# Re-ordering of the last-head schedule on the tensor, scalar and vector engines: early output-projection tiles interleaved with the final delta-rule and attention heads

A Trainium2 kernel in raw Bass, reviewed for correctness before it was run.

## The reference

~~~python
import math
import jax
import jax.numpy as jnp
from jax import lax
import numpy as np
D_MODEL = 2048
BATCH = 1
SEQ = 256
DEPTH = 2
N_META = 16
CHUNK = 64
Q_BLOCK = 128
NORM_EPS = 1e-6
A_HEADS = 8
A_HEAD_DIM = 128
A_Q_RANK = 512
A_KV_RANK = 256
IDX_HEADS = 16
IDX_DIM = 64
TOPK_MAX = 256
TOPK_FRAC = 4
B_HEADS = 8
B_HEAD_DIM = 128
CONV_K = 4
C_HEADS = 8
C_QK_DIM = 256
C_V_DIM = 512
ROT_BASE = 10000.0
D_FF = -(-8 * D_MODEL // (3 * 256)) * 256
A_WIDTH = A_HEADS * A_HEAD_DIM
B_WIDTH = B_HEADS * B_HEAD_DIM
HY_IN_SIZES = (A_Q_RANK, A_KV_RANK, IDX_DIM, IDX_HEADS, 3 * B_WIDTH, B_WIDTH, B_HEADS, B_HEADS)
HY_IN_COLS = sum(HY_IN_SIZES)
C_QK_WIDTH = C_HEADS * C_QK_DIM
C_V_WIDTH = C_HEADS * C_V_DIM
RET_IN_SIZES = (C_QK_WIDTH, C_QK_WIDTH, C_V_WIDTH, C_V_WIDTH)
RET_IN_COLS = sum(RET_IN_SIZES)
N_EVEN = (DEPTH + 1) // 2
N_ODD = DEPTH // 2
kernel_name = 'hybrid_dsa_gdn_retention_trunk'
def _split(x, sizes):
    out, start = [], 0
    for s in sizes:
        out.append(x[..., start:start + s])
        start += s
    return out
def _rms(x):
    xf = x.astype(jnp.float32)
    return xf * lax.rsqrt(jnp.mean(xf * xf, axis=-1, keepdims=True) + NORM_EPS)
def rmsnorm(x, gain):
    return (_rms(x) * gain.astype(jnp.float32)).astype(x.dtype)
def l2norm(x):
    xf = x.astype(jnp.float32)
    return (xf * lax.rsqrt(jnp.sum(xf * xf, axis=-1, keepdims=True) + NORM_EPS)).astype(x.dtype)
def _to_chunks(a):
    front = (-N_META) % CHUNK
    a = jnp.pad(a, [(0, 0), (front, 0)] + [(0, 0)] * (a.ndim - 2))
    b, tp = a.shape[:2]
    a = a.reshape((b, tp // CHUNK, CHUNK) + a.shape[2:])
    return jnp.moveaxis(a, 3, 1)
def _from_chunks(a, t):
    b, h, n, c, d = a.shape
    a = a.reshape(b, h, n * c, d)[:, :, n * c - t:]
    return jnp.moveaxis(a, 1, 2)
def _causal_conv(x, w):
    c = x.shape[-1]
    return lax.conv_general_dilated(
        x, w.reshape(CONV_K, 1, c).astype(x.dtype), window_strides=(1,),
        padding=[(CONV_K - 1, 0)], dimension_numbers=('NWC', 'WIO', 'NWC'),
        feature_group_count=c)
def _rotate_pairs(x, pos):
    d = x.shape[-1]
    inv = 1.0 / (ROT_BASE ** jnp.linspace(0.0, 1.0, d // 2, dtype=jnp.float32))
    ang = pos.astype(jnp.float32)[:, None] * inv[None, :]
    cos, sin = jnp.cos(ang)[:, None, :], jnp.sin(ang)[:, None, :]
    x1 = x[..., 0::2].astype(jnp.float32)
    x2 = x[..., 1::2].astype(jnp.float32)
    y = jnp.stack([x1 * cos - x2 * sin, x1 * sin + x2 * cos], axis=-1)
    return y.reshape(x.shape).astype(x.dtype)
def dsa_attention(c_q, c_kv, k_idx_raw, w_idx_raw, q_norm, w_uq, w_qidx, kv_norm, w_ukv,
                  kidx_norm, n_ctx):
    b, t, _ = c_q.shape
    cq = rmsnorm(c_q, q_norm)
    q = (cq @ w_uq).reshape(b, t, A_HEADS, A_HEAD_DIM)
    q_idx = (cq @ w_qidx).reshape(b, t, IDX_HEADS, IDX_DIM)
    kv = (rmsnorm(c_kv, kv_norm) @ w_ukv).reshape(b, t, A_HEADS, 2 * A_HEAD_DIM)
    k, v = kv[..., :A_HEAD_DIM], kv[..., A_HEAD_DIM:]
    k_idx = rmsnorm(k_idx_raw, kidx_norm).astype(jnp.float32)
    w_idx = w_idx_raw.astype(jnp.float32) * (IDX_HEADS * IDX_DIM) ** -0.5
    top_k = min(TOPK_MAX, n_ctx // TOPK_FRAC)
    scale = A_HEAD_DIM ** -0.5
    n_blk = -(-t // Q_BLOCK)
    pad = n_blk * Q_BLOCK - t
    key_pos = jnp.arange(t)
    def blocks(a):
        a = jnp.pad(a, [(0, 0), (0, pad)] + [(0, 0)] * (a.ndim - 2))
        return jnp.moveaxis(a.reshape((b, n_blk, Q_BLOCK) + a.shape[2:]), 1, 0)
    def one_block(args):
        blk, q_b, qi_b, wi_b = args
        q_pos = blk * Q_BLOCK + jnp.arange(Q_BLOCK)
        causal = key_pos[None, :] <= q_pos[:, None]
        dots = jax.nn.relu(jnp.einsum('bqhd,bsd->bqhs', qi_b.astype(jnp.float32), k_idx))
        score = jnp.einsum('bqh,bqhs->bqs', wi_b, dots)
        score = jnp.where(causal[None], score, -jnp.inf)
        _, sel = lax.top_k(score, top_k)
        valid = sel <= q_pos[None, :, None]
        k_sel = jax.vmap(lambda kk, ii: kk[ii])(k, sel)
        v_sel = jax.vmap(lambda vv, ii: vv[ii])(v, sel)
        logits = jnp.einsum('bqhd,bqkhd->bqhk', q_b, k_sel).astype(jnp.float32) * scale
        logits = jnp.where(valid[:, :, None, :], logits, -jnp.inf)
        p = jax.nn.softmax(logits, axis=-1).astype(v.dtype)
        return jnp.einsum('bqhk,bqkhd->bqhd', p, v_sel)
    out = lax.map(one_block, (jnp.arange(n_blk), blocks(q), blocks(q_idx), blocks(w_idx)))
    out = jnp.moveaxis(out, 0, 1).reshape(b, n_blk * Q_BLOCK, A_WIDTH)
    return out[:, :t]
def _chunk_gated_delta(q, k, v, beta, g):
    f32 = jnp.float32
    t = q.shape[1]
    qc, kc, vc = (_to_chunks(a.astype(f32)) for a in (q, k, v))
    bc = _to_chunks(beta[..., None])[..., 0]
    gcum = jnp.cumsum(_to_chunks(g[..., None])[..., 0], axis=-1)
    lower = jnp.tril(jnp.ones((CHUNK, CHUNK), bool))
    strict = jnp.tril(jnp.ones((CHUNK, CHUNK), bool), -1)
    decay = jnp.exp(jnp.where(lower, gcum[..., :, None] - gcum[..., None, :], -jnp.inf))
    kb = kc * bc[..., None]
    a_mat = jnp.where(strict, jnp.einsum('bhnid,bhnjd->bhnij', kb, kc) * decay, 0.0)
    eye = jnp.eye(CHUNK, dtype=f32)
    t_mat = lax.linalg.triangular_solve(eye + a_mat, jnp.broadcast_to(eye, a_mat.shape),
                                        left_side=True, lower=True, unit_diagonal=True)
    u = t_mat @ (vc * bc[..., None])
    w = t_mat @ (kb * jnp.exp(gcum)[..., None])
    qk = jnp.einsum('bhnid,bhnjd->bhnij', qc, kc) * decay
    qg = qc * jnp.exp(gcum)[..., None]
    kd = kc * jnp.exp(gcum[..., -1:] - gcum)[..., None]
    g_last = jnp.exp(gcum[..., -1])
    def step(state, xs):
        u_i, w_i, qg_i, qk_i, kd_i, gl_i = xs
        v_new = u_i - w_i @ state
        o_i = qg_i @ state + qk_i @ v_new
        state = state * gl_i[..., None, None] + jnp.swapaxes(kd_i, -1, -2) @ v_new
        return state, o_i
    b, h = qc.shape[:2]
    state0 = jnp.zeros((b, h, B_HEAD_DIM, B_HEAD_DIM), f32)
    xs = tuple(jnp.moveaxis(a, 2, 0) for a in (u, w, qg, qk, kd, g_last))
    _, o = lax.scan(step, state0, xs)
    return _from_chunks(jnp.moveaxis(o, 0, 2), t)
def gated_deltanet(qkv, z, beta_raw, a_raw, conv_w, a_log, dt_bias, o_norm):
    b, t, _ = qkv.shape
    f32 = jnp.float32
    qkv = jax.nn.silu(_causal_conv(qkv, conv_w))
    q, k, v = _split(qkv, (B_WIDTH, B_WIDTH, B_WIDTH))
    shp = (b, t, B_HEADS, B_HEAD_DIM)
    q = l2norm(q.reshape(shp)) * B_HEAD_DIM ** -0.5
    k = l2norm(k.reshape(shp))
    v = v.reshape(shp)
    beta = jax.nn.sigmoid(beta_raw.astype(f32))
    g = -jnp.exp(a_log.astype(f32)) * jax.nn.softplus(a_raw.astype(f32) + dt_bias.astype(f32))
    o = _chunk_gated_delta(q, k, v, beta, g)
    o = rmsnorm(o, o_norm) * jax.nn.silu(z.reshape(shp).astype(f32))
    return o.reshape(b, t, B_WIDTH).astype(qkv.dtype)
def _chunk_retention(q, k, v):
    f32 = jnp.float32
    t = q.shape[1]
    qc, kc, vc = (_to_chunks(a.astype(f32)) for a in (q, k, v))
    log_gamma = jnp.log(1.0 - 2.0 ** (-5.0 - jnp.arange(C_HEADS, dtype=f32)))
    pos = jnp.arange(CHUNK, dtype=f32)
    rel = pos[:, None] - pos[None, :]
    dmask = jnp.where(rel >= 0, jnp.exp(jnp.maximum(rel, 0.0)[None] * log_gamma[:, None, None]), 0.0)
    scores = jnp.einsum('bhnid,bhnjd->bhnij', qc, kc) * dmask[None, :, None]
    o_intra = scores @ vc
    q_decay = jnp.exp((pos + 1.0)[None, :] * log_gamma[:, None])
    k_decay = jnp.exp((CHUNK - 1.0 - pos)[None, :] * log_gamma[:, None])
    chunk_decay = jnp.exp(CHUNK * log_gamma)
    qd = qc * q_decay[None, :, None, :, None]
    kd = kc * k_decay[None, :, None, :, None]
    def step(r, xs):
        qd_i, kd_i, v_i = xs
        o_i = qd_i @ r
        r = r * chunk_decay[None, :, None, None] + jnp.swapaxes(kd_i, -1, -2) @ v_i
        return r, o_i
    b, h = qc.shape[:2]
    r0 = jnp.zeros((b, h, C_QK_DIM, C_V_DIM), f32)
    _, o_inter = lax.scan(step, r0, tuple(jnp.moveaxis(a, 2, 0) for a in (qd, kd, vc)))
    return _from_chunks(o_intra + jnp.moveaxis(o_inter, 0, 2), t)
def hybrid_mixer(h, w_in, q_norm, w_uq, w_qidx, kv_norm, w_ukv, kidx_norm,
                 conv_w, a_log, dt_bias, o_norm, w_out, n_ctx):
    c_q, c_kv, k_idx, w_idx, qkv, z, beta_raw, a_raw = _split(h @ w_in, HY_IN_SIZES)
    o_a = dsa_attention(c_q, c_kv, k_idx, w_idx, q_norm, w_uq, w_qidx, kv_norm, w_ukv,
                        kidx_norm, n_ctx)
    o_b = gated_deltanet(qkv, z, beta_raw, a_raw, conv_w, a_log, dt_bias, o_norm)
    return jnp.concatenate([o_a, o_b], axis=-1) @ w_out
def retention_mixer(h, w_in, w_out):
    b, t, _ = h.shape
    q, k, v, gate = _split(h @ w_in, RET_IN_SIZES)
    pos = jnp.arange(t)
    q = _rotate_pairs(q.reshape(b, t, C_HEADS, C_QK_DIM), pos)
    k = _rotate_pairs(k.reshape(b, t, C_HEADS, C_QK_DIM), pos) * C_QK_DIM ** -0.5
    o = _chunk_retention(q, k, v.reshape(b, t, C_HEADS, C_V_DIM))
    o = _rms(o).astype(h.dtype).reshape(b, t, C_V_WIDTH)
    return (jax.nn.silu(gate) * o) @ w_out
def swiglu(h, w_gate, w_up, w_down):
    return (jax.nn.silu(h @ w_gate) * (h @ w_up)) @ w_down
def setup_inputs(seed: int = 0) -> dict:
    key = jax.random.key(seed)
    keys = iter(jax.random.split(key, 32))
    f32 = jnp.float32
    def normal(shape, scale):
        return jax.random.normal(next(keys), shape, f32) * scale
    def gain(shape):
        return 1.0 + normal(shape, 0.02)
    ne, no = N_EVEN, N_ODD
    a_log = jnp.log(jax.random.uniform(next(keys), (ne, B_HEADS), f32, 1.0, 16.0))
    dt = jnp.exp(jax.random.uniform(next(keys), (ne, B_HEADS), f32,
                                    math.log(1e-3), math.log(1e-1)))
    return {
        'x': normal((BATCH, SEQ, D_MODEL), 1.0),
        'meta_tokens': normal((N_META, D_MODEL), 1.0),
        'mix_norm_pre': gain((DEPTH, D_MODEL)),
        'mix_norm_post': gain((DEPTH, D_MODEL)),
        'ffn_norm_pre': gain((DEPTH, D_MODEL)),
        'ffn_norm_post': gain((DEPTH, D_MODEL)),
        'hy_w_in': normal((ne, D_MODEL, HY_IN_COLS), D_MODEL ** -0.5),
        'dsa_q_norm': gain((ne, A_Q_RANK)),
        'dsa_w_uq': normal((ne, A_Q_RANK, A_WIDTH), A_Q_RANK ** -0.5),
        'dsa_w_qidx': normal((ne, A_Q_RANK, IDX_HEADS * IDX_DIM), A_Q_RANK ** -0.5),
        'dsa_kv_norm': gain((ne, A_KV_RANK)),
        'dsa_w_ukv': normal((ne, A_KV_RANK, 2 * A_WIDTH), A_KV_RANK ** -0.5),
        'dsa_kidx_norm': gain((ne, IDX_DIM)),
        'gdn_conv_w': normal((ne, CONV_K, 3 * B_WIDTH), CONV_K ** -0.5),
        'gdn_a_log': a_log,
        'gdn_dt_bias': dt + jnp.log(-jnp.expm1(-dt)),
        'gdn_o_norm': gain((ne, B_HEAD_DIM)),
        'hy_w_out': normal((ne, A_WIDTH + B_WIDTH, D_MODEL), (A_WIDTH + B_WIDTH) ** -0.5),
        'ret_w_in': normal((no, D_MODEL, RET_IN_COLS), D_MODEL ** -0.5),
        'ret_w_out': normal((no, C_V_WIDTH, D_MODEL), C_V_WIDTH ** -0.5),
        'ffn_w_gate': normal((DEPTH, D_MODEL, D_FF), D_MODEL ** -0.5),
        'ffn_w_up': normal((DEPTH, D_MODEL, D_FF), D_MODEL ** -0.5),
        'ffn_w_down': normal((DEPTH, D_FF, D_MODEL), D_FF ** -0.5),
    }
def reference(x, meta_tokens, mix_norm_pre, mix_norm_post, ffn_norm_pre, ffn_norm_post,
              hy_w_in, dsa_q_norm, dsa_w_uq, dsa_w_qidx, dsa_kv_norm, dsa_w_ukv, dsa_kidx_norm,
              gdn_conv_w, gdn_a_log, gdn_dt_bias, gdn_o_norm, hy_w_out,
              ret_w_in, ret_w_out, ffn_w_gate, ffn_w_up, ffn_w_down):
    b, seq, _ = x.shape
    meta = jnp.broadcast_to(meta_tokens[None].astype(x.dtype), (b, N_META, D_MODEL))
    h = jnp.concatenate([meta, x], axis=1)
    for layer in range(DEPTH):
        i = layer // 2
        u = rmsnorm(h, mix_norm_pre[layer])
        if layer % 2 == 0:
            u = hybrid_mixer(u, hy_w_in[i], dsa_q_norm[i], dsa_w_uq[i], dsa_w_qidx[i],
                             dsa_kv_norm[i], dsa_w_ukv[i], dsa_kidx_norm[i], gdn_conv_w[i],
                             gdn_a_log[i], gdn_dt_bias[i], gdn_o_norm[i], hy_w_out[i], seq)
        else:
            u = retention_mixer(u, ret_w_in[i], ret_w_out[i])
        h = h + rmsnorm(u, mix_norm_post[layer])
        u = swiglu(rmsnorm(h, ffn_norm_pre[layer]), ffn_w_gate[layer], ffn_w_up[layer],
                   ffn_w_down[layer])
        h = h + rmsnorm(u, ffn_norm_post[layer])
    return h[:, N_META:]
_drawn_inputs = setup_inputs
def setup_inputs(seed=0):
    import zlib
    import numpy as np
    out = dict(_drawn_inputs(seed))
    spreads = {}
    factors = {'ffn_norm_post': 2.968, 'dsa_kv_norm': 4.69, 'gdn_o_norm': 8.0}
    for name, (base, spread) in spreads.items():
        noise = np.random.default_rng([zlib.crc32(name.encode()), seed]).standard_normal(out[name].shape)
        drawn = base * np.exp(spread * noise) if base else spread * noise
        out[name] = jnp.asarray(drawn.astype(out[name].dtype))
    for name, factor in factors.items():
        out[name] = (out[name] * factor).astype(out[name].dtype)
    return out
~~~

## The kernel before

This version passed the check below.

Parts that the change does not touch are left out, as marked.

~~~python
from contextlib import ExitStack
import numpy as np
import concourse.bass as bass
from concourse import mybir
F32 = mybir.dt.float32
F32R = mybir.dt.float32r
ACT = mybir.ActivationFunctionType
ALU = mybir.AluOpType
AX = mybir.AxisListType
P = 128
D = 2048
META = 16
SEQ = 256
T = META + SEQ
KC = D // P
DFF = 5632
HEADS = 8
EPS = 1e-6
BLK = [(0, 128), (128, 128), (256, 16)]
ROW = [(0, 128), (128, 256), (384, 272)]
ROWS_W = 656
TOPK = 64
IDX_HEADS = 16
IDX_DIM = 64
CH = 91
NCH = 3
LP = CH * NCH
LEVELS = 7
WHOLE = 5
HALF = DFF // P // 2
SUB = HALF // 2
QB = [(0, 91), (91, 91), (182, 90)]
QROW = [(0, 91), (91, 182), (273, 272)]
KROW = [(0, 0, 272), (272, 91, 181), (453, 182, 90)]
RROW = [(0, 0, 256), (256, 112, 144)]
R_TAIL = T - 32
REL_W = 400 + 4 * 16
MASKED = -1.0e30
NONCAUSAL = -3.0e38
TAKEN = -3.4e38
TAKEN_EDGE = -3.3e38
# ... lines 42 to 54 left out
LAG = 3
INDEX_Q = (12, 24, 12)
# ... lines 57 to 61 left out
N_DOTS = FULL1 + IDX_HEADS
INDEX_AT = {(1, 0): (0, 1)}
# ... lines 64 to 67 left out
TOP_AT = {(1, 9 + m): [(0, m)] for m in range(TOPK // 8 - 1)}
# ... lines 69 to 77 left out
EARLY_K = [0, 1, 2, 3, 4, 8, 9, 10, 11, 12, 13, 14]
LATE_K = [5, 6, 7, 15]
EARLY_W = len(EARLY_K) * P
# ... lines 81 to 97 left out
LAST_AT, SLOT_FREE = last_table()
# ... lines 99 to 103 left out
def trunk(nc, a, out):
    ctx = ExitStack()
    st = stage_table()
    with ctx:
        def sb(name, shape, dt=F32, c=ctx):
            return c.enter_context(nc.sbuf_tensor(name, shape, dt))
        def sem(name):
            return ctx.enter_context(nc.semaphore(name))
# ... lines 112 to 226 left out
        ps = ctx.enter_context(nc.psum_tensor("ps", [P, 8, 512], F32))
# ... lines 228 to 254 left out
        LA = Steps(sem("lat_act"), "squared rooted hi_q hi_kv beta_exp exp ln a_exp decayed")
        LP_ = Steps(sem("lat_pe"), "summed index_w columns")
        LV = Steps(sem("lat_dve"), "pairs recip norm_q norm_kv lo shifted dt max abs one packed softplus nea decay "
# ... lines 258 to 262 left out
        TV = Steps(sem("top_dve"), " ".join(f"m{i} r{i}" for i in range(TOPK // 8)) + " chosen")
# ... lines 264 to 267 left out
        CV = Steps(sem("conv_dve"), "t00 t01 t02 t03 t10 t11 t12 t13 t20 t21 t22 t23")
        CA = Steps(sem("conv_act"), "silu0 silu1 silu2 gate")
        DP = Steps(sem("dsa_pe"), "logits vturned turned attended")
        DV = Steps(sem("dsa_dve"), "scored maxed recips y_lo")
        DA = Steps(sem("dsa_act"), "vt exped probs values turned y_hi")
        GP = Steps(sem("gdn_pe"), "spread scores turned tm0 "
                   + " ".join(f"y{i} z{i} t{i}" for i in range(1, WHOLE))
                   + " y5 z5 zt5 y6 zt6 w v0 k0 v1 k1 v2 o2")
        GA = Steps(sem("gdn_act"), "ln rnorm decayed decmat tm0 "
                   + " ".join(f"y{i} tt{i}" for i in range(1, WHOLE)) + " y5 y6 w vn0 vn1 vn2")
        GV = Steps(sem("gdn_dve"), "select kq kb arg masked mats at0 tt0 rows "
# ... lines 279 to 283 left out
        GG = Steps(sem("gdn_pool"), " ".join(f"lev{i}" for i in range(1, WHOLE)))
        FP = Steps(sem("gate_pe"), "osum")
        FA = Steps(sem("gate_act"), "o ln rnorm y_hi")
        FV = Steps(sem("gate_dve"), "om0 om1 y_lo")
        RP = Steps(sem("ret_pe"), "vt0 vt1 vt2 vt3 scores o osum")
        RV = Steps(sem("ret_dve"), "s s2 recip gr y y_lo")
        RA = Steps(sem("ret_act"), "dmask vr0 vr1 k_tail vr2 vr3 g0 g1 osq g2 rooted g3 y_hi")
        RG = Steps(sem("ret_pool"), "q k pair sum")
# ... lines 292 to 302 left out
        FFN_W = SUB * P
        FULL = 16 * P
        HALF_W = 8 * P
# ... lines 306 to 383 left out
        FROM = [0, 0, 0, 0, 0, META, META, META]
# ... lines 385 to 390 left out
        def _(pe):
# ... lines 392 to 795 left out
                gdn_y(g, 5, False)
                part(i, 2, 6, 8, lambda: gdn_z_ready(g, 5))
                gdn_z(g, 5, False)
                index_pair(i, 9)
                part(i, 2, 8, 10, lambda: gdn_y_ready(g, 6))
                gdn_y(g, 6, False)
                if d is not None:
                    dsa_attend(d)
                part(i, 2, 10, 12, lambda: gdn_z_ready(g, 6))
                gdn_z(g, 6, False)
                index_pair(i, 10)
                part(i, 2, 12, 13)
                gdn_w(g)
                index_pair(i, 11)
                part(i, 2, 13, 14)
                gdn_v(g, 0)
                part(i, 2, 14, 16)
                gdn_o(g, 0)
                index_pair(i, 12)
                part(i, 3, 0, 3)
                gdn_v(g, 1)
                index_pair(i, 13)
                part(i, 3, 3, 6)
                gdn_o(g, 1)
                index_pair(i, 14)
                part(i, 3, 6, 9)
                gdn_v(g, 2)
                index_pair(i, 15)
                part(i, 3, 9, 12)
                gdn_o(g, 2)
                if d is not None:
                    dsa_end(d)
                if first:
                    pe.wait_ge(relued, INDEX_AT[1, 15][-1] + 1)
                elif isinstance(i, int):
                    pe.wait_ge(relued, N_DOTS)
                gdn_sums(i)
                part(i, 3, 12, 16)
            part(0, 0, 0, 8)
            pe.wait_ge(LA.sem, LA.after("squared"))
            for k in range(4):
                mm(ps[:, BK_D1, 0:T], ones[:], q_index[:, k], k == 0, k == 3)
            for k in range(2):
                mm(ps[:, BK_0, 0:T], ones[:], q_index[:, 4 + k], k == 0, k == 1)
            mm(ps[:, BK_1, 0:T], ones[:], q_index[:, 6], True, True).then_inc(LP_.sem, 1)
            part(0, 0, 8, 16)
            for b in range(2):
                nc.tensor.transpose(ps[:, BK_3, 16 * b:16 * b + 16], lat[0:16, 7, b * P:(b + 1) * P], ident[0:16, 0:16])
            pe.wait_ge(LV.sem, LV.after("pairs"))
            mm(ps[:, BK_3, 32:34], v_h[0:16, 1, :], fold[0:16, 24:26], True, True).then_inc(LP_.sem, 1)
            part(0, 1, 0, 16)
            part(0, 2, 0, 16)
            part(0, 3, 0, 16)
            pe.wait_ge(LV.sem, LV.after("lo"))
            for t in range(8):
                open_tile(INDEX_Q[0] + t // 4, INDEX_Q[2] + t)
                if t % 4 == 2:
                    pe.wait_ge(lo_ready, 2 * (INDEX_Q[0] + t // 4) + 2)
                multiply(ps[:, t % 2, 0:T], t // 4, 4 * (t % 4), 4, lambda k: cq_hi[:, k], lambda k: cq_lo[:, k]
                         ).then_inc(products, 1)
            pe.wait_ge(drained, INDEX_Q[2] + 8)
            def columns():
                pe.wait_ge(LV.sem, LV.after("scan2"))
                for w in range(2):
                    for n in range(NCH):
                        c0 = (w * NCH + n) * HEADS
                        last = nc.tensor.transpose(ps[0:CH, BK_2, c0:c0 + HEADS], gb8[:, w, n * CH:(n + 1) * CH],
                                                   ident[0:HEADS, 0:HEADS])
                last.then_inc(LP_.sem, 1)
            mixer_body(1, 0, None, None)
            mixer_body(2, 1, 0, None)
            with pe.Fori(0, HEADS - LAG) as i:
                mixer_body(i + 3, i + 2, i + 1, i)
            def mix(n, k0, k1):
                piece, _, tile, _ = LAST_AT[f"mix{n}"]
                if k0 == 0:
                    open_tile(piece, tile)
                last = multiply(ps[:, tile % 2, 0:T], piece % 2, k0, k1 - k0, lambda k: y_hi[:, EARLY_K[k0 + k]],
                                lambda k: y_lo[:, EARLY_K[k0 + k]], k0 == 0, k1 == len(EARLY_K), piece=piece)
                if k1 == len(EARLY_K):
                    last.then_inc(products, 1)
            g = HEADS - 1
            dsa_q(5)
            out_sum(g - 1)
            dsa_kv(5, BK_0)
            gdn_spread(g, g - 1)
            pe.wait_ge(FV.sem, FV.after("y_lo", g - 2))
            mix(0, 0, 4)
            dsa_logits(5, g)
            mix(0, 4, 8)
            gdn_scores(g)
            mix(0, 8, 10)
            gdn_turn(g)
            mix(1, 0, 5)
            gdn_tm0(g)
            mix(1, 5, 7)
            pe.wait_ge(FV.sem, FV.after("y_lo", g - 1))
            mix(0, 10, 12)
            mix(1, 7, 9)
            gdn_y(g, 1)
            mix(1, 9, 12)
            gdn_z(g, 1)
            mix(2, 0, 4)
            gdn_y(g, 2)
            mix(2, 4, 8)
            gdn_z(g, 2)
            dsa_turn(5)
            mix(2, 8, 12)
            gdn_y(g, 3)
            mix(3, 0, 4)
            dsa_attend(5)
            gdn_z(g, 3)
            mix(3, 4, 12)
            dsa_end(5)
            dsa_q(6)
            gdn_y(g, 4)
            dsa_kv(6)
            gdn_z(g, 4)
            mix(4, 0, 4)
            gdn_y(g, 5)
            mix(4, 4, 8)
            dsa_logits(6)
            gdn_z(g, 5)
            mix(4, 8, 12)
            gdn_y(g, 6)
            mix(5, 0, 4)
            gdn_z(g, 6)
            mix(5, 4, 8)
            gdn_w(g)
            mix(5, 8, 12)
            gdn_v(g, 0)
            mix(6, 0, 4)
            dsa_turn(6)
            gdn_o(g, 0)
            mix(6, 4, 8)
            gdn_v(g, 1)
            mix(6, 8, 12)
            gdn_o(g, 1)
            mix(7, 0, 4)
            dsa_attend(6)
            gdn_v(g, 2)
            mix(7, 4, 8)
            gdn_o(g, 2)
            mix(7, 8, 12)
            out_sum(g)
            dsa_end(6)
            dsa_q(7)
            dsa_kv(7)
            mix(8, 0, 4)
            dsa_logits(7)
            mix(8, 4, 12)
            mix(9, 0, 12)
            dsa_turn(7)
            mix(10, 0, 12)
            dsa_attend(7)
            for n in range(11, KC):
                mix(n, 0, 12)
            pe.wait_ge(DV.sem, DV.after("y_lo", HEADS - 1))
            pe.wait_ge(FV.sem, FV.after("y_lo", HEADS - 1))
            for b in range(4):
                piece, _, tile, _ = LAST_AT[f"late{b}"]
                for t in range(4):
                    if t % 2 == 0:
                        pe.wait_ge(lo_ready, 2 * piece + 1 + t // 2)
                    pe.wait_ge(drained, tile + t - 3)
                    multiply(ps[:, BK_0 + t, 0:T], piece % 2, 4 * t, 4, lambda k: y_hi[:, LATE_K[k]],
                             lambda k: y_lo[:, LATE_K[k]]).then_inc(products, 1)
            sum_all(1, 0)
            def ffn(layer, norm):
                t0 = FROM[norm]
                w = T - t0
                for half in range(2):
                    n = 2 * layer + half
                    from_x(f"up{n}", HALF, norm=norm if half == 0 else None, t0=t0)
                    out_proj(f"down{n}", 2, SUB, FFN_W,
                             lambda k: mid_hi[:, k * w:(k + 1) * w], lambda k: mid_lo[:, k * w:(k + 1) * w], t0,
                             norm + 1 if half else None,
                             lambda k: pe.wait_ge(mid_lo_ready, HALF * n + k + 1))
            ffn(0, 2)
            base, _, tile0 = st["ret_in"]
            def ret_tile(i, s, t0=0):
                if isinstance(i, int) and s < 4:
                    pe.wait_ge(lo_ready, 2 * (base + s) + 1)
                else:
                    open_tile(base + 12 * i + s, tile0 + 12 * i + s)
                multiply(ps[:, s % 2, t0:T], s % 2, 0, KC, lambda k: x_hi[:, k, t0:T], lambda k: x_lo[:, k, t0:T],
                         piece=base + 12 * i + s).then_inc(products, 1)
            def turn_v(i, j):
                pe.wait_ge(drained, tile0 + 12 * i + 4 + j + 1)
                if j:
                    pe.wait_ge(RA.sem, RA.after(f"vr{j - 1}", i))
                for b, (q0, n) in enumerate(BLK[:2]):
                    last = nc.tensor.transpose(ps[0:n, BK_D1, b * P:(b + 1) * P], v_t[:, q0:q0 + n], ident[:])
                if j == 3:
# ... lines 990 to 1042 left out
        def _(act):
# ... lines 1044 to 1372 left out
                split_head(i, 2, (1,))
                index_pair(i, 5)
                gdn_y(g, 2)
                if d is not None:
                    dsa_exp(d)
                index_pair(i, 6)
                gdn_y(g, 3)
                index_pair(i, 7)
                if d is not None:
                    dsa_probs(d)
                gdn_y(g, 4)
                split_head(i, 3, (0,))
                if d is not None:
                    dsa_values(d)
                    dsa_turned(d)
                index_pair(i, 8)
                gdn_y(g, 5)
                split_head(i, 3, (1,))
                index_pair(i, 9)
                gdn_y(g, 6)
                if d is not None:
                    dsa_y(d)
                if f is not None:
                    out_y(f)
                gate_of(g, f)
                silu(i, 0, g)
                silu(i, 1, g)
                index_pair(i, 10)
                gdn_w(g)
                index_pair(i, 11)
                gdn_v(g, 0)
                gdn_square(i)
                index_pair(i, 12)
                split_head(i, 4, (0,))
                index_pair(i, 13)
                gdn_v(g, 1)
                split_head(i, 4, (1,))
                index_pair(i, 14)
                index_pair(i, 15)
                gdn_v(g, 2)
                out_take(g)
                silu(i, 2, g)
            silu(0, 0, None)
            silu(0, 1, None)
            mixer_body(1, 0, None, None)
            mixer_body(2, 1, 0, None)
            with act.Fori(0, HEADS - LAG) as i:
                mixer_body(i + 3, i + 2, i + 1, i)
            def split_last(name, width, parts=(0, 1), second=0):
                piece = LAST_AT[name][0] + second
                for p in parts:
                    if p >= len(halves(width)):
                        continue
                    cut, count = halves(width)[p]
                    if p == 0:
                        act.wait_ge(piece_in[piece % 2], 16 * (piece // 2 + 1))
                    act.wait_ge(products, SLOT_FREE[piece - 2][p])
                    nc.scalar.activation(w_hi[:, piece % 2, cut], raw[:, piece % 2, cut], ACT.Copy
                                         ).then_inc(hi_ready, count)
            g = HEADS - 1
            split_dsa(5, 1, 4 * P)
            table(ACT.Ln)
            split_last("mix0", EARLY_W, (0,))
            gdn_ln(g)
            out_ln(g - 1)
            dsa_vt(5, BK_0)
            split_last("mix0", EARLY_W, (1,))
            gdn_rnorm(g)
            gdn_decayed(g)
            out_rnorm(g - 1)
            split_last("mix1", EARLY_W, (0,))
            gdn_decmat(g)
            split_last("mix1", EARLY_W, (1,))
            gdn_tm0(g)
            out_y(g - 1)
            split_last("mix2", EARLY_W)
            dsa_exp(5)
            gdn_y(g, 1)
            dsa_probs(5)
            gdn_y(g, 2)
            split_last("mix3", EARLY_W)
            dsa_values(5)
            dsa_turned(5)
            split_last("dsa6", 4 * P)
            gdn_y(g, 3)
            dsa_y(5)
            split_last("dsa6", 4 * P, second=1)
            split_last("mix4", EARLY_W, (0,))
            gdn_y(g, 4)
            dsa_vt(6)
            split_last("mix4", EARLY_W, (1,))
            gdn_y(g, 5)
            split_last("mix5", EARLY_W)
            dsa_exp(6)
            gdn_y(g, 6)
            dsa_probs(6)
            gate_of(g, g - 1)
            split_last("mix6", EARLY_W)
            gdn_w(g)
            split_last("mix7", EARLY_W, (0,))
            gdn_v(g, 0)
            split_last("mix7", EARLY_W, (1,))
            dsa_values(6)
            dsa_turned(6)
            gdn_v(g, 1)
            split_last("dsa7", 4 * P)
            dsa_y(6)
            gdn_v(g, 2)
            out_take(g)
            split_last("dsa7", 4 * P, second=1)
            out_ln(g)
            split_last("mix8", EARLY_W)
            dsa_vt(7)
            out_rnorm(g)
            split_last("mix9", EARLY_W)
            out_y(g)
            dsa_exp(7)
            split_last("mix10", EARLY_W)
            dsa_probs(7)
            split_last("mix11", EARLY_W)
            dsa_values(7)
            dsa_turned(7)
            split_last("mix12", EARLY_W)
            dsa_y(7)
            for n in range(13, KC):
                split_last(f"mix{n}", EARLY_W)
            split_last("late0", FULL)
            table(ACT.Sqrt)
            tile0 = st["mix_out"][2]
            for b in range(4):
                for t in range(4):
                    n = 4 * b + t
                    if t == 0 and b < 3:
                        split_last(f"late{b + 1}", FULL)
                    square(1, n, n % 2, u, drained, tile0 + n + 1)
                    if n < KC - 4:
                        weigh(1, n)
                    elif t < 2:
                        split_next("up0", 0, -1, 4, FULL, (t,))
                    elif t == 2:
                        split_next("up0", 0, 0, 4, FULL, (0,))
            take_root(1, r_col)
            for n in range(KC - 4, KC):
                weigh(1, n)
            split_next("up0", 0, 0, 4, FULL, (1,))
            def ffn(layer, norm):
                w = T - FROM[norm]
                for half in range(2):
                    n = 2 * layer + half
                    if half == 0:
                        fill_x(norm, False, lambda parts: split_opening(f"up{n}", 4, parts))
                    def mid_hi_of(j, slot):
                        act.wait_ge(mid_ready, HALF * n + j + 1)
                        apart()
                        nc.scalar.activation(mid_hi[:, bass.ds(j * w, w)], ffn_m[:, slot, 0:w], ACT.Copy
                                             ).then_inc(mid_hi_ready, 1)
                    def body(i, last):
                        for s in range(2):
                            j = 2 * i + s
                            opened = half == 0 and isinstance(i, int) and i == 0
                            first = opened and s == 0
                            if not opened:
                                split_next(f"up{n}", i, 2 * s, 4, FULL)
                            act.wait_ge(drained, st[f"up{n}"][2] + 4 * i + 2 * s + 1)
                            nc.scalar.activation(ffn_g[:, s, 0:w], ffn_g[:, s, 0:w], ACT.Silu).then_inc(gate_silu, 1)
                            if not first:
                                split_next(f"up{n}", i, 2 * s + 1, 4, FFN_W if last and s else FULL)
                            mid_hi_of(j, s)
                    rounds(act, HALF // 2, body, peeled=1 - half)
                    more = layer == 0 or half == 0
                    out_proj(f"down{n}", 2, FFN_W, FULL if more else None, norm + 1 if half else None,
                             "ret_in" if half and layer == 0 else None)
            ffn(0, 2)
            fill_x(4, False, lambda parts: split_opening("ret_in", 12, parts))
            base, _, tile0 = st["ret_in"]
            act.wait_ge(const1_in, CONSTS1)
            act.wait_ge(rel_in, 16)
            def ret_y(i):
                act.wait_ge(RV.sem, RV.after("y", i))
                apart()
                nc.scalar.activation(mid_hi[:, bass.ds(i * 4 * SEQ, 4 * SEQ)],
                                     ret_sq[:].rearrange("p j t -> p (j t)"), ACT.Copy).then_inc(RA.sem, 1)
            def ret_round(i, last):
                def copy_v(j):
                    act.wait_ge(RP.sem, RP.after(f"vt{j}", i))
                    if j == 3:
                        nc.scalar.activation(v_tail_rows, ps[:, BK_D1, 2 * P:3 * P], ACT.Copy)
                    nc.scalar.activation(v_rows[:, 0:2, j * P:(j + 1) * P],
                                         ps[:, BK_D1, 0:2 * P].rearrange("p (b t) -> p b t", b=2), ACT.Copy
                                         ).then_inc(RA.sem, 1)
                def silu_g(j):
                    act.wait_ge(drained, tile0 + 12 * i + 8 + j + 1)
                    nc.scalar.activation(ret_g[:, j], ret_g[:, j], ACT.Silu).then_inc(RA.sem, 1)
# ... lines 1566 to 1607 left out
        def _(dve):
            V = nc.vector
# ... lines 1610 to 1919 left out
            def gdn_tt0(i):
# ... lines 1921 to 1923 left out
                V.tensor_tensor(tt, each(ident[0:CH, 0:CH]), at_l, ALU.subtract).then_inc(GV.sem, 1)
            def gdn_level(i, l):
                if l >= WHOLE:
                    z, m = 1 << l, min(1 << l, CH - (1 << l))
# ... lines 1928 to 1955 left out
                                ).then_inc(FV.sem, 1)
            def mixer_body(i, g, f, d):
                first = isinstance(i, int) and i == 1
                if d is not None:
                    dsa_lo(d, 1, 4 * P)
                    dsa_take_q(d)
                    dsa_take_k(d)
                    dve.wait_ge(quarter_hi, d + 1)
                    V.tensor_tensor(w_lo[:, 0, 0:4 * P], raw[:, 0, 0:4 * P], w_hi[:, 0, 0:4 * P], ALU.subtract
                                    ).then_inc(quarter_lo, 1)
                    dve.wait_ge(hi_ready, 2 * dsa_at(d)[0] + 5)
                    V.tensor_tensor(w_lo[:, 0, 4 * P:8 * P], raw[:, 0, 4 * P:8 * P], w_hi[:, 0, 4 * P:8 * P],
                                    ALU.subtract).then_inc(lo_ready, 1)
                    dsa_lo(d, 2, FULL, 1)
                if first:
                    gdn_select(g)
                    dve.wait_ge(LP_.sem, LP_.after("columns"))
                    V.tensor_copy(cols[:, 0:2].rearrange("p a n t -> p (a n t)"),
                                  ps[0:CH, BK_2, 0:2 * NCH * HEADS]).then_inc(LV.sem, 1)
                    dve.wait_ge(LV.sem, LV.after("cols01"))
                gdn_kq(g)
                gdn_kb(g)
                gdn_arg(g)
                index_pair(i, 0)
                split_lo_part(i, 1, (0, 1))
                index_pair(i, 1)
                gdn_mask(g)
                gdn_mats(g)
                gdn_tt0(g)
                split_lo_part(i, 1, (2, 3))
                index_pair(i, 2)
                if first:
                    dve.wait_ge(LA.sem, LA.after("decayed"))
                    V.tensor_tensor(cols[:, 3], cols[:, 1], cols[:, 2], ALU.mult).then_inc(LV.sem, 1)
                    dve.wait_ge(LV.sem, LV.after("cols3"))
                gdn_rows(g)
                index_pair(i, 3)
                take_tile(i, 0)
                index_pair(i, 4)
                gdn_level(g, 1)
                if d is not None:
                    dsa_score(d)
                index_pair(i, 5)
                gdn_level(g, 2)
                split_lo_part(i, 2, (0, 1))
                index_pair(i, 6)
                if d is not None:
                    dsa_recip(d)
                gdn_level(g, 3)
                split_lo_part(i, 2, (2, 3))
                index_pair(i, 7)
                take_tile(i, 1)
                gdn_level(g, 4)
                conv(i, 0, range(4))
                index_pair(i, 8)
                gdn_level(g, 5)
                conv(i, 1, (0, 1))
                if f is not None:
                    out_gate(f)
                split_lo_part(i, 3, (0, 1))
                index_pair(i, 9)
                gdn_level(g, 6)
                conv(i, 1, (2, 3))
                split_lo_part(i, 3, (2, 3))
                if d is not None:
                    dsa_y(d)
                if f is not None:
                    out_y(f)
                index_pair(i, 10)
                index_pair(i, 11)
                take_tile(i, 2)
                gdn_state(g, 0)
                conv(i, 2, range(4))
                index_pair(i, 12)
                index_pair(i, 13)
                gdn_state(g, 1)
                gdn_select(i)
                split_lo_part(i, 4, range(4))
                index_pair(i, 14)
                index_pair(i, 15)
                take_tile(i, 3)
            mixer_body(1, 0, None, None)
            mixer_body(2, 1, 0, None)
            with dve.Fori(0, HEADS - LAG) as i:
                mixer_body(i + 3, i + 2, i + 1, i)
            def last_lo(name, width, start=0, end=2, second=0):
                piece = LAST_AT[name][0] + second
                split_lo(piece % 2, width, piece, start, end)
            def take_mix(n):
                _, sig, tile, _ = LAST_AT[f"mix{n}"]
                dve.wait_ge(products, sig + 2)
                V.tensor_copy(u_part[:, n], ps[:, tile % 2, 0:T]).then_inc(drained, 1)
            g = HEADS - 1
            dsa_lo(5, 1, 4 * P)
            dsa_take_q(5)
            dsa_take_k(5)
            last_lo("mix0", EARLY_W)
            gdn_kq(g)
            gdn_kb(g)
            gdn_arg(g)
            last_lo("mix1", EARLY_W, 0, 1)
            gdn_mask(g)
            gdn_mats(g)
            gdn_tt0(g)
            out_gate(g - 1)
            last_lo("mix1", EARLY_W, 1)
            out_y(g - 1)
            dsa_score(5)
            gdn_rows(g)
            take_mix(0)
            last_lo("mix2", EARLY_W)
            dsa_recip(5)
            gdn_level(g, 1)
            take_mix(1)
            gdn_level(g, 2)
            last_lo("mix3", EARLY_W)
            last_lo("dsa6", 4 * P)
            gdn_level(g, 3)
            take_mix(2)
            dsa_y(5)
            last_lo("dsa6", 4 * P, second=1)
            take_mix(3)
            dsa_take_q(6)
            last_lo("mix4", EARLY_W, 0, 1)
            dsa_take_k(6)
            gdn_level(g, 4)
            last_lo("mix4", EARLY_W, 1)
            dsa_score(6)
            gdn_level(g, 5)
            last_lo("mix5", EARLY_W)
            take_mix(4)
            gdn_level(g, 6)
            dsa_recip(6)
            last_lo("mix6", EARLY_W)
            take_mix(5)
            gdn_state(g, 0)
            last_lo("mix7", EARLY_W)
            gdn_state(g, 1)
            take_mix(6)
            dsa_y(6)
            last_lo("dsa7", 4 * P)
            last_lo("dsa7", 4 * P, second=1)
            take_mix(7)
            dsa_take_q(7)
            last_lo("mix8", EARLY_W, 0, 1)
            dsa_take_k(7)
            last_lo("mix8", EARLY_W, 1)
            out_gate(g)
            dsa_score(7)
            last_lo("mix9", EARLY_W)
            out_y(g)
            take_mix(8)
            dsa_recip(7)
            last_lo("mix10", EARLY_W)
            take_mix(9)
            last_lo("mix11", EARLY_W)
            take_mix(10)
            last_lo("mix12", EARLY_W)
            dsa_y(7)
            for n in range(13, KC):
                take_mix(n - 2)
                last_lo(f"mix{n}", EARLY_W)
            take_mix(KC - 2)
            last_lo("late0", FULL)
            take_mix(KC - 1)
            for b in range(4):
                _, sig, _, _ = LAST_AT[f"late{b}"]
                for t in range(4):
                    dve.wait_ge(products, sig + t + 1)
                    V.tensor_tensor(u[:, 4 * b + t], u_part[:, 4 * b + t], ps[:, BK_0 + t, 0:T], ALU.add
                                    ).then_inc(drained, 1)
                    if t < 2 and b < 3:
                        last_lo(f"late{b + 1}", FULL, t, t + 1)
                    elif b == 3 and 0 < t < 3:
                        split_lo(0, FULL, st["up0"][0], t - 1, t)
            def ffn(layer, norm):
                t0 = FROM[norm]
                w = T - t0
                for half in range(2):
                    n = 2 * layer + half
                    if half == 0:
                        fill_x(norm, st[f"up{n}"][0] + 1)
                    _, sig, _ = st[f"up{n}"]
                    def body(i, last):
                        for s in range(2):
                            j = 2 * i + s
                            opened = half == 0 and isinstance(i, int) and i == 0
                            first = opened and s == 0
                            b0 = BK_0 if first else 0
                            if not opened:
                                split_next(f"up{n}", i, 2 * s, 4, FULL)
                            dve.wait_ge(products, sig + 8 * i + 4 * s + 2)
                            V.tensor_tensor(ffn_g[:, s, 0:w], ps[:, b0, t0:T], r_pre[:, t0:T], ALU.mult
                                            ).then_inc(drained, 1)
                            if not first:
                                split_next(f"up{n}", i, 2 * s + 1, 4, FFN_W if last and s else FULL)
                            dve.wait_ge(products, sig + 8 * i + 4 * s + 4)
                            V.tensor_tensor(ffn_m[:, s, 0:w], ps[:, b0 + 1, t0:T], r_pre[:, t0:T], ALU.mult
                                            ).then_inc(drained, 1)
                            dve.wait_ge(drained, st[f"up{n}"][2] + 4 * i + 2 * s + 2)
                            dve.wait_ge(gate_silu, HALF * n + j + 1)
                            V.tensor_tensor(ffn_m[:, s, 0:w], ffn_m[:, s, 0:w], ffn_g[:, s, 0:w], ALU.mult
                                            ).then_inc(mid_ready, 1)
                            dve.wait_ge(mid_hi_ready, HALF * n + j + 1)
                            V.tensor_tensor(mid_lo[:, bass.ds(j * w, w)], ffn_m[:, s, 0:w],
                                            mid_hi[:, bass.ds(j * w, w)], ALU.subtract).then_inc(mid_lo_ready, 1)
                    rounds(dve, HALF // 2, body, peeled=1 - half)
                    more = layer == 0 or half == 0
                    out_proj(f"down{n}", 2, FFN_W, FULL if more else None, t0, half == 1,
                             norm + 1 if half else None)
            ffn(0, 2)
            fill_x(4, st["ret_in"][0] + 1)
            dve.wait_ge(const1_in, CONSTS1)
            for c in range(2):
                last = V.tensor_tensor(rope[:, c], rope[:, c], r_pre[:], ALU.mult)
            last.then_inc(rope_ready, 1)
            dve.wait_ge(rope_ready, 1)
            base, sig, tile0 = st["ret_in"]
            def ret_finish(i):
                dve.wait_ge(RV.sem, RV.after("recip", i))
                dve.wait_ge(RA.sem, RA.after("g3", i))
                V.tensor_tensor(ret_g, ret_g, ret_r[:].unsqueeze(1).to_broadcast([P, 4, SEQ]), ALU.mult
                                ).then_inc(RV.sem, 1)
                dve.wait_ge(RV.sem, RV.after("gr", i))
                dve.wait_ge(RP.sem, RP.after("osum", i))
                V.tensor_tensor(ret_sq[:].rearrange("p j t -> p (j t)"),
                                ps[:, BK_0:BK_1 + 1].rearrange("p b t -> p (b t)"),
                                ret_g.rearrange("p j t -> p (j t)"), ALU.mult).then_inc(RV.sem, 1)
                if isinstance(i, int) and i == HEADS - 1:
# ... lines 2185 to 2245 left out
        def _(pool):
            G = nc.gpsimd
# ... lines 2248 to 2350 left out
def kernel(**inputs):
# ... lines 2352 to 2406 left out
    arrays["log_gamma"] = np.tile(log_gamma.astype(np.float32), (P, 1))
# ... lines 2408 to 2417 left out
    aps = {k: nc.dram_tensor(f"in_{k}", v.shape, mybir.dt.from_np(v.dtype), kind="ExternalInput").ap()
           for k, v in arrays.items()}
    out = nc.dram_tensor("out_t", (P, KC, SEQ), F32, kind="ExternalOutput").ap()
# ... lines 2421 to 2425 left out
~~~

## The change

The change tightens the tail after the mixer loop, where the early part of the output projection fills gaps between the last gated-delta head and attention heads 5 to 7. The tensor engine takes four chunks of tile 1 in one run before it waits for the gated output of head `g - 1`. The vector engine issues weight low parts by halves and drains tile 0 sooner. The scalar engine splits `mix6` ahead of the attention probabilities. No arithmetic or buffer changes.

~~~diff
--- before.py
+++ after.py
@@ -887,12 +887,11 @@
             mix(0, 8, 10)
             gdn_turn(g)
             mix(1, 0, 5)
             gdn_tm0(g)
-            mix(1, 5, 7)
+            mix(1, 5, 9)
             pe.wait_ge(FV.sem, FV.after("y_lo", g - 1))
             mix(0, 10, 12)
-            mix(1, 7, 9)
             gdn_y(g, 1)
             mix(1, 9, 12)
             gdn_z(g, 1)
             mix(2, 0, 4)
@@ -1464,11 +1463,11 @@
             gdn_y(g, 5)
             split_last("mix5", EARLY_W)
             dsa_exp(6)
             gdn_y(g, 6)
+            split_last("mix6", EARLY_W)
             dsa_probs(6)
             gate_of(g, g - 1)
-            split_last("mix6", EARLY_W)
             gdn_w(g)
             split_last("mix7", EARLY_W, (0,))
             gdn_v(g, 0)
             split_last("mix7", EARLY_W, (1,))
@@ -2047,10 +2046,11 @@
                 V.tensor_copy(u_part[:, n], ps[:, tile % 2, 0:T]).then_inc(drained, 1)
             g = HEADS - 1
             dsa_lo(5, 1, 4 * P)
             dsa_take_q(5)
+            last_lo("mix0", EARLY_W, 0, 1)
             dsa_take_k(5)
-            last_lo("mix0", EARLY_W)
+            last_lo("mix0", EARLY_W, 1)
             gdn_kq(g)
             gdn_kb(g)
             gdn_arg(g)
             last_lo("mix1", EARLY_W, 0, 1)
@@ -2059,14 +2059,15 @@
             gdn_tt0(g)
             out_gate(g - 1)
             last_lo("mix1", EARLY_W, 1)
             out_y(g - 1)
+            last_lo("mix2", EARLY_W, 0, 1)
+            take_mix(0)
             dsa_score(5)
             gdn_rows(g)
-            take_mix(0)
-            last_lo("mix2", EARLY_W)
+            gdn_level(g, 1)
+            last_lo("mix2", EARLY_W, 1)
             dsa_recip(5)
-            gdn_level(g, 1)
             take_mix(1)
             gdn_level(g, 2)
             last_lo("mix3", EARLY_W)
             last_lo("dsa6", 4 * P)
@@ -2079,15 +2080,16 @@
             last_lo("mix4", EARLY_W, 0, 1)
             dsa_take_k(6)
             gdn_level(g, 4)
             last_lo("mix4", EARLY_W, 1)
+            last_lo("mix5", EARLY_W)
+            gdn_level(g, 5)
             dsa_score(6)
-            gdn_level(g, 5)
-            last_lo("mix5", EARLY_W)
             take_mix(4)
+            last_lo("mix6", EARLY_W, 0, 1)
             gdn_level(g, 6)
             dsa_recip(6)
-            last_lo("mix6", EARLY_W)
+            last_lo("mix6", EARLY_W, 1)
             take_mix(5)
             gdn_state(g, 0)
             last_lo("mix7", EARLY_W)
             gdn_state(g, 1)
~~~

## The check

The check is the build for the chip, then a run in the instruction-level simulator with its race detector on. The run must end, and the outputs must be finite and agree with the reference within bounds. The ways it can end:

A. it passes
B. a data race: two accesses to the same memory (SBUF, PSUM or DRAM) that nothing orders, a PSUM bank conflict among them
C. a semaphore race: a wait that different increments can meet, or an increment or clear that is not ordered with a wait and can change what the wait sees
D. deadlock or hang: instructions wait on each other for ever, whether the build finds the cycle, the simulator stops, or the run times out
E. NaN or inf turns up in an output or on the way
F. wrong values: finite, but they differ from the reference by more than the check allows
G. a read of memory that was never written or still holds another tile's data, or an access out of bounds
H. the build refuses the kernel: no space, an operand or instruction that the hardware rules do not allow, or a check of the builder such as low-precision accumulation
I. the chip stops the program with an error

## The review, before the run

Several helpers (`multiply`, `split_lo`, `last_table`) are not shown, so their behaviour is inferred from their callers.

**Operands of the moved tensor work.** `EARLY_K[5:9]` is 8, 9, 10, 11, which are delta heads 0 to 3. These are covered by the earlier wait `FV.after("y_lo", g - 2)`, with `g - 2` = 5. `mix(0, 10, 12)` uses 13 and 14 (heads 5 and 6) and still follows the wait for `g - 1`. Safe.

**Deadlock, tile 1.** Chunk 8 of mix1 needs the second low half of mix1. The vector engine writes it with `last_lo("mix1", EARLY_W, 1)`, before `out_y(g - 1)`. Its predecessors `gdn_tt0` and `out_gate(g - 1)` need nothing later from the tensor engine. Safe.

**Deadlock, other moves.**
- `last_lo("mix0", EARLY_W, 0, 1)` between `dsa_take_q(5)` and `dsa_take_k(5)` follows the pattern already used for mix4 and mix8.
- `last_lo("mix5", EARLY_W)` before `gdn_level(g, 5)` needs the scalar split that follows scalar `gdn_y(g, 5)`. That needs only level 4.
- `dsa_score(6)` after level 5 still precedes what scalar `dsa_exp(6)` needs. Level 5 needs only scalar y5, which comes earlier.
- mix6 low half 0 before level 6 needs the scalar split after `gdn_y(g, 6)`. That needs level 5 and mix4 finished, and both come earlier.
- mix2 half 1 after level 1 is safe, because the tensor engine reaches `gdn_z(g, 1)` without it.

**Counts on `products`.** This deserves the least trust. `take_mix` waits for `sig + 2`, so each mix tile gives two increments. `mix` itself adds one, when `k1 == len(EARLY_K)`. The other must come inside `multiply`, where the first half of the weight piece is finished. `HALF_W = 8 * P`, and an 11-chunk `FFN_W` piece goes through the same `halves`, so the boundary is very likely chunk 8 and the increment sits on chunk 7.

Let S be the `sig` of mix0. Before the change:
- `mix(0, 4, 8)` gives S+1.
- `mix(1, 5, 7)` stops just short of chunk 7.
- `mix(0, 10, 12)` gives S+2.
- `mix(1, 7, 9)` gives S+3.

After the change:
- `mix(0, 4, 8)` gives S+1.
- `mix(1, 5, 9)` passes chunk 7 and gives S+2.
- `mix(0, 10, 12)` gives only S+3.

`LAST_AT` and `SLOT_FREE` come from `last_table()`, which the diff does not touch. Two consumers read S+2 as "mix0 is finished":
- `take_mix(0)` copies `ps[:, tile % 2, 0:T]` at S+2. The tensor engine may still have to accumulate chunks 10 and 11 into that bank. The wait on `y_lo` of `g - 1` orders vector before tensor, and nothing orders `mix(0, 10, 12)` before the copy. The change also moves `take_mix(0)` closer to that point. The PSUM notes of the Trainium skill say that a tensor write and a vector read of one bank and quadrant must be kept apart by a semaphore.
- Scalar `split_last("mix2", EARLY_W)` waits for `SLOT_FREE[piece - 2][1]`, again S+2. It then overwrites chunks 8 to 11 of the `w_hi` slot that mix0 chunks 10 and 11 still read.

All increments come from one in-order engine, so this is not an ambiguous semaphore. The count is reached too early for what its waiters assume. In time the six or so matmuls may finish first, giving right numbers. A detector that follows ordering still sees unordered accesses.

From mix1's end onward the count is S+4 as before, so later tiles are unaffected. Shapes, dtypes, numerics and initialisation are unchanged.

Chances: A 13%, B 76%, C 3%, D 4%, E 0.5%, F 2%, G 1%, H 0.5%, I 0%.

Forecast: B.

## The result

The version failed with a data race.

~~~text
RaceCondition: Single-core race (core 0)
READ(w_hi) without proper synchronization with prior op WRITE(w_hi) which is Activation instruction #477, but this READ is only synchronized with Activation instructions through #475.
Prior Instruction I-9216 : ACT Activation wait:S[products]>=108 out=[dt.float32r@w_hi_set+1024:[[4096, 128], [1, 512]]] in=[dt.float32@raw_set+1024:[[4096, 128], [1, 512]], 0, 1, 0] func=ActivationFunctionType.Copy  update:S[hi_ready]++1
Current Instruction I-2752 :  PE Matmult wait:S[gate_dve]>=21 out=[dt.float32@ps_set:[[4096, 128], [1, 272]]] in=[dt.float32r@y_hi_set+3536:[[4352, 128], [1, 272]], dt.float32r@w_hi_set+1280:[[4096, 128], [1, 128]]] start_tensor_calc=False stop_tensor_calc=False tile_size=(128, 128) tile_position=(0, 0) 
~~~

## The repair

A later version passed the same check. Against the failing version:

~~~diff
--- before.py
+++ after.py
@@ -882,23 +882,23 @@
             pe.wait_ge(FV.sem, FV.after("y_lo", g - 2))
             mix(0, 0, 4)
             dsa_logits(5, g)
             mix(0, 4, 8)
             gdn_scores(g)
             mix(0, 8, 10)
             gdn_turn(g)
             mix(1, 0, 5)
             gdn_tm0(g)
-            mix(1, 5, 9)
+            mix(1, 5, 7)
+            gdn_y(g, 1)
             pe.wait_ge(FV.sem, FV.after("y_lo", g - 1))
             mix(0, 10, 12)
-            gdn_y(g, 1)
-            mix(1, 9, 12)
+            mix(1, 7, 12)
             gdn_z(g, 1)
             mix(2, 0, 4)
             gdn_y(g, 2)
             mix(2, 4, 8)
             gdn_z(g, 2)
             dsa_turn(5)
             mix(2, 8, 12)
             gdn_y(g, 3)
             mix(3, 0, 4)
~~~

## Why

**Which instructions raced.** A row of `w_hi` holds 4096 elements, which makes two slots of 2048, or 16 chunks of 128 each.

- The write covers 512 elements from 1024. That is chunks 8 to 11 of slot 0.
- The read covers 128 elements from 1280, which is chunk 10 of the same slot. Its moving operand starts at 3536 = 13 * 272 in `y_hi`, and `EARLY_K[10]` is 13.
- The read waits for `S[gate_dve]>=21`. The three gate steps `om0 om1 y_lo` over heads 0 to 6 give 3 * 7 = 21, so this is `pe.wait_ge(FV.sem, FV.after("y_lo", g - 1))`.

The read is therefore the first matmul of `mix(0, 10, 12)`.

The write is the second half of `split_last("mix2", EARLY_W)`. mix0's own second half was already needed by `mix(0, 8, 10)`, so it was ordered. The next early-weight piece for this half of the slot in the scalar stream is mix2. Its wait is `act.wait_ge(products, SLOT_FREE[piece - 2][p])`, here 108.

**Why the wait passes too soon.** `products` is a plain count, and `SLOT_FREE` fixes in advance which count frees a slot half. Call the count before mix0 S. If each mix tile gives one increment after chunk 7 and one at its end, then S+2 is meant to say that mix0 has finished. That makes S = 106.

- Before the change, the order was mix0 chunk 7 (107), `mix(1, 5, 7)` without an increment, `mix(0, 10, 12)` (108), then `mix(1, 7, 9)` (109).
- After it, `mix(1, 5, 9)` passes mix1's chunk 7 while mix0 still lacks chunks 10 and 11. That increment makes 108.

The scalar engine takes 108 as leave to overwrite mix0's chunks 8 to 11. The tensor engine then waits for `y_lo` of head 6. That wait orders it after the scalar work behind `y_lo`, but not after the mix2 splits that follow `out_y(g - 1)`. This fits "only synchronized with Activation instructions through #475" against write #477, if #475 is `out_y(g - 1)` and the two mix2 halves are #476 and #477. The body of `out_y` is left out, so that numbering is an inference.

**The repair.** The lines that cure the fault are `mix(1, 5, 7)` before the gate wait and `mix(1, 7, 12)` after `mix(0, 10, 12)`. mix1's chunk 7 now comes after mix0's last chunk, so 108 again means that mix0 is complete. This restores the real order and does not merely silence the check.

Moving `gdn_y(g, 1)` ahead of the gate wait has no part in this account of the race. It gives the tensor engine work before the wait. Neither edit was run alone.

The repair touches only the tensor engine's stream. All the scalar and vector moves of the change stay in the version that passed, so they are not the cause by themselves.

**Not settled.** The bodies of `multiply` and `last_table` are left out, so the increment after chunk 7 is inferred from the report and from the repair. `take_mix(0)` waits for `sig + 2` and had the same hole on its PSUM bank. The check stopped at `w_hi`, so no run shows that second race. Nor does any run show the size of the numerical error.

## On a chip

The fault can show there. By the Trainium skill's architecture overview the engines run in parallel and meet only at semaphores, so the scalar engine may replace mix0's weight chunks before the tensor engine has read them, and an output-projection tile would then come out finite but wrong. By the code, `take_mix(0)` could also read its PSUM bank while mix0 is still accumulating; where the two accesses meet, the skill's PSUM page describes a collision error with mostly wrong data. No chip run is shown.

## The review in hindsight

The forecast was right, and so was the cause. The deciding step was to lay the `products` increments out in tensor-engine order before and after the change. That showed `mix(1, 5, 9)` giving S+2 while the untouched table still read S+2 as the end of mix0. The review named both consumers, and its second, `split_last("mix2", EARLY_W)` overwriting `w_hi` chunks 8 to 11, is the one that the tool reported.

One hedged guess may have leaned the wrong way for the `w_hi` pair: "In time the six or so matmuls may finish first, giving right numbers." The report lists the write as the prior operation, which suggests that in the simulated run the overwrite came first. It prints no times. The code allows that order. The tensor engine stops at `pe.wait_ge(FV.sem, FV.after("y_lo", g - 1))`, which needs the vector engine's `out_y(g - 1)`. The scalar engine goes straight from its own `out_y(g - 1)` to the two mix2 halves, with 108 already reachable. The letter does not depend on it.

## What to carry to other kernels

When one counting semaphore serves several tiles and its thresholds come from a fixed table, the order of the increments is part of the contract. After moving any piece of work that carries an increment, list the increments in program order again and check each waiter's number against the event that it is meant to name. Do this also for partial pieces, where an increment may sit inside a helper at a half boundary. A later semaphore wait by the reader covers at most what is ordered before that signal, not writes that another engine issues after it.
